# A change to a kernel

A Trainium2 kernel in raw Bass. Each change is traced through the code before it is run; then its result is given, and at the end why.

## The inputs

From the reference program:

~~~python
D_MODEL = 1024
BATCH = 1
SEQ = 1024
DEPTH = 2
DEC_BATCH = 8
DEC_SEQ = 4
PAST_LEN = 2048
PAGE_SIZE = 128
HEAD_DIM = 64
A_HEADS = 4
A_KV_HEADS = 2
IDX_HEADS = 4
IDX_DIM = 64
TOPK_MAX = 256
Q_BLOCK = 128
B_HEADS = 4
B_DK = 64
B_DV = 64
C_HEADS = 4
C_PATTERNS = ((128, 1), (512, 4), (2048, 16))
C_MAX_WINDOW = 2048
D_HEADS = 4
RET_DECAY_BASE = 5.0
ROPE_BASE = 10000.0
LIN_CHUNK = 64
N_BUCKETS = 32
MAX_DISTANCE = 2048
D_FF = -(-8 * D_MODEL // (3 * 256)) * 256
EPS = 1e-6
NEG_BIG = -1e30
F_FLOOR = 1e-30
D_IN = sum(w for _, w in IN_SPLITS)
MIX_WIDTH = (A_HEADS + C_HEADS + D_HEADS) * HEAD_DIM + B_HEADS * B_DV
kernel_name = 'hymba_style_dsa_hgrn2_dilated_retention_step'
F32 = jnp.float32
_drawn_inputs = setup_inputs
def setup_inputs(seed: int = 0) -> dict:
    key = jax.random.key(seed)
    ks = jax.random.split(key, 20)
    n_pages = PAST_LEN // PAGE_SIZE
    n_used = DEC_BATCH * n_pages
    n_pool = n_used + (n_used + 3) // 4
    c_buf = min(C_MAX_WINDOW, PAST_LEN)
    nrm = lambda k, shape, s: s * jax.random.normal(k, shape, F32)
    page_table = jax.random.permutation(ks[7], n_pool)[:n_used].reshape(DEC_BATCH, n_pages).astype(jnp.int32)
    return {
        'x_prompt': nrm(ks[0], (BATCH, SEQ, D_MODEL), 1.0),
        'x_sample': nrm(ks[1], (DEC_BATCH, DEC_SEQ, D_MODEL), 1.0),
        'cache_a_kv': nrm(ks[2], (DEPTH, n_pool, PAGE_SIZE, 2, A_KV_HEADS, HEAD_DIM), 1.0),
        'cache_a_kidx': nrm(ks[3], (DEPTH, n_pool, PAGE_SIZE, IDX_DIM), 1.0),
        'cache_c_kv': nrm(ks[4], (DEPTH, DEC_BATCH, c_buf, 2, C_HEADS, HEAD_DIM), 1.0),
        'state_hgrn': nrm(ks[5], (DEPTH, DEC_BATCH, B_HEADS, B_DK, B_DV), 1.0),
        'state_ret': nrm(ks[6], (DEPTH, DEC_BATCH, D_HEADS, HEAD_DIM, HEAD_DIM), 1.0),
        'page_table': page_table,
        'norm_mix': 1.0 + nrm(ks[8], (DEPTH, D_MODEL), 0.05),
        'w_in': nrm(ks[9], (DEPTH, D_MODEL, D_IN), D_MODEL ** -0.5),
        'hgrn_lb_logits': nrm(ks[10], (DEPTH, B_HEADS * B_DK), 1.0),
        'hgrn_norm': 1.0 + nrm(ks[11], (DEPTH, B_DV), 0.05),
        'rel_bias': nrm(ks[12], (N_BUCKETS, A_HEADS + C_HEADS), 0.1),
        'w_out': nrm(ks[13], (DEPTH, MIX_WIDTH, D_MODEL), MIX_WIDTH ** -0.5),
        'norm_ffn': 1.0 + nrm(ks[14], (DEPTH, D_MODEL), 0.05),
        'w_gate': nrm(ks[15], (DEPTH, D_MODEL, D_FF), D_MODEL ** -0.5),
        'w_up': nrm(ks[16], (DEPTH, D_MODEL, D_FF), D_MODEL ** -0.5),
        'w_down': nrm(ks[17], (DEPTH, D_FF, D_MODEL), D_FF ** -0.5),
        'norm_final': 1.0 + nrm(ks[18], (D_MODEL,), 0.05),
    }
def setup_inputs(seed=0):
    import zlib
    import numpy as np
    out = dict(_drawn_inputs(seed))
    spreads = {}
    factors = {'rel_bias': 4.374}
    for name, (base, spread) in spreads.items():
        noise = np.random.default_rng([zlib.crc32(name.encode()), seed]).standard_normal(out[name].shape)
        drawn = base * np.exp(spread * noise) if base else spread * noise
        out[name] = jnp.asarray(drawn.astype(out[name].dtype))
    for name, factor in factors.items():
        out[name] = (out[name] * factor).astype(out[name].dtype)
    return out
~~~

## The kernel

This version passes the check below. Parts that the changes do not touch are left out, as marked.

~~~python
from contextlib import ExitStack
import math
import numpy as np
import concourse.bass as bass
from concourse import mybir
F32 = mybir.dt.float32
F32R = mybir.dt.float32r
BF16 = mybir.dt.bfloat16
U32 = mybir.dt.uint32
I32 = mybir.dt.int32
ALU = mybir.AluOpType
ACT = mybir.ActivationFunctionType
AX = mybir.AxisListType.X
P = 128
D = 1024
DEPTH = 2
SEQ = 1024
NB, NT = 8, 4
NS = NB * NT
TT = SEQ + NS
KR = D // P
NCH, CW = 3, TT // 3
TILES = SEQ // P
PAST, PAGE, NPAGE, POOL = 2048, 128, 16, 160
E = 64
H = 4
FF = 2816
FR = FF // P
TOPK = 256
EPS = 1e-6
NEG = -1e30
F_FLOOR = 1e-30
SW = PAST + NS
CK = 896
CW_KEYS = CK + NS
SLOT = 8 * 132
NSLOT = 4
J_A, J_B, J_CV, J_C, J_D, J_OUT, J_GU = 0, 7, 15, 17, 21, 29, 37
PART = 6
NPART, LASTR = FR // PART, FR % PART
PJ = 2 * PART + KR
NJOBS = J_GU + NPART * PJ + 2 * LASTR + KR
PROJ_JOBS = 7 + 8 + 6 + 8
_c = [0]
def _take(n):
    _c[0] += n
    return _c[0] - n
C_ONES, C_BD, C_ROT = _take(P), _take(P), _take(P)
C_LM = _take(8 * P)
C_ID = C_LM
C_QD, C_KD = _take(2 * P), _take(2 * P)
C_QDS, C_KDS = _take(2 * NT), _take(2 * NT)
C_EBD = _take(2 * 16)
C_REP = _take(P)
C_TOK = _take(NS)
C_TRI = _take(P)
C_SEQM = _take(NS)
C_NM = _take(NB)
C_BITF = _take(32)
NCONST = _c[0]
DECAYS = H * (P + NS)
LINE = 2180
XO, MIX, AQ, AV, BI, CR, CV, SC, SS, QZA, WORK = (
    0, 8448, 16896, 20064, 21252, 23556, 27780, 30084, 35332, 34308, 37412)
SQ, VAR = 8448, 16896
BR, WKEY, IQ, RELU, IQZ, IOWN, FLAGS = 0, 6336, 8448, 11616, 13664, 14176, 11616
IKB = [CR, CR + 2048, CR + 4096, BR]
NIK = len(IKB)
HALF = PAST // 2
KB = [WKEY, MIX, 14848]
SP, SPT = 10560, 12672
LOGITS = [[10560, 11584, 12608], [0, 1024, 2048]]
BIAS = [WKEY, 3072]
PTS = [[13632, 14656], [5120, 6144]]
QF, KG, TB, ATT_B, ATT_D = AQ, AQ + 2 * TT, WKEY, 12672, AQ
ZB = AQ
TW = [0, 528, 264, 128, 64, 32, 16, 8]
KT = SC
ST, SIN, VB, KTS, ATS = KT + 2048, KT + 3072, KT + 4096, KT + 6144, KT + 6400
DILB, CP, CPT, QZC = 7168, 0, 1024, 2304
CB = [AQ, AQ + 2 * CK, BI]
ROPE, DEC, DR, DV = CR, CR + 2 * TT, AQ, CV
MIXD = MIX + 6 * TT
HNH, HDH = 8448, 16896
HDL = HDH + PART * TT
WH = HDL + PART * TT
SIL = WH + NSLOT * 1024
HT = SIL + 3 * CW
INIT = 16896
SCO = [0, 384, 896, 1536, 2304, 3200]
def build(nc, xT, wjobs, gains, consts, bits_u, ropet, decays, onehot, linemask, relb, lblog, ptab,
          ikT, kT_pool, v_pool, ckT, cv, sh, sr,
          yT, akT, aikT, avP, avS, ckTo, cvP, cvS, hgP, hgS, rtP, rtS):
    ctx = ExitStack()
    with ctx:
        def sb(name, shape, dt=F32, stack=ctx):
            return stack.enter_context(nc.sbuf_tensor(name, shape, dt))
        with ExitStack() as once:
            Hn = sb("Hn", [P, KR, TT], F32, once)
            WS = sb("WS", [P, NSLOT, SLOT], F32, once)
            U = sb("U", [P, WORK], F32, once)
        HnR = sb("HnR", [P, KR, TT], F32R)
        WSR = sb("WSR", [P, NSLOT, SLOT], F32R)
        sb("U_0", [P, HNH])
        HNHR = sb("HNHR", [P, KR, TT], F32R)
        HDHR = sb("HDHR", [P, PART * TT], F32R)
        HDLR = sb("HDLR", [P, PART * TT], F32R)
        WHR = sb("WHR", [P, NSLOT, 1024], F32R)
        sb("U_1", [P, WORK - SIL])
        X = U[:, XO:XO + KR * TT].rearrange("p (r t) -> p r t", t=TT)
        CT = sb("CT", [P, NCONST])
        BITU = sb("BITU", [P, 32], U32)
        GN = sb("GN", [P, 2 * KR * DEPTH + KR + DEPTH])
        LBL = sb("LBL", [P, 2, DEPTH])
        LBS = sb("LBS", [P, DEPTH, 2])
        sm = sb("sm", [P, 160])
        smu = sb("smu", [P, 32], U32)
        dgt = sb("dgt", [P, 2, P])
        PT = sb("PT", [1, NB * NPAGE], I32)
        PS = ctx.enter_context(nc.psum_tensor("PS", [P, 8, 512], F32))
        PSF = PS[:, :, :].rearrange("p b n -> p (b n)")
        bline = nc.dram_tensor("bline", (8, LINE), F32, kind="Internal").ap()
        btile = nc.dram_tensor("btile", (8, P, SEQ), F32, kind="Internal").ap()
        bsamp = nc.dram_tensor("bsamp", (8, NT, SW), F32, kind="Internal").ap()
        xres = nc.dram_tensor("xres", (P, KR, TT), F32, kind="Internal").ap()
        bdil = nc.dram_tensor("bdil", (H, NT, CW_KEYS), F32, kind="Internal").ap()
        init_in = ctx.enter_context(nc.semaphore("init_in"))
        line_ps = ctx.enter_context(nc.semaphore("line_ps"))
        line_sb = ctx.enter_context(nc.semaphore("line_sb"))
        line_out = ctx.enter_context(nc.semaphore("line_out"))
        line_tab = ctx.enter_context(nc.semaphore("line_tab"))
        lb_step = ctx.enter_context(nc.semaphore("lb_step"))
        layer_done = ctx.enter_context(nc.semaphore("layer_done"))
        layer_go = ctx.enter_context(nc.semaphore("layer_go"))
        scrap = ctx.enter_context(nc.semaphore("scrap"))
        w_in = [ctx.enter_context(nc.semaphore(f"w_in{i}")) for i in range(NSLOT)]
        layer_sems = []
        def sem(name):
            s = ctx.enter_context(nc.semaphore(name))
            layer_sems.append(s)
            return s
        nrm_sq, nrm_sum, nrm_var, nrm_std, nrm_done = map(sem, ("nrm_sq", "nrm_sum", "nrm_var", "nrm_std", "nrm_done"))
        pj_ps, pj_ev = sem("pj_ps"), sem("pj_ev")
        out_dma, x_out, x_in = sem("out_dma"), sem("x_out"), sem("x_in")
        sc_ps, sc_relu, sc_acc = sem("sc_ps"), sem("sc_relu"), sem("sc_acc")
        iqz0, iqz = sem("iqz0"), sem("iqz")
        ik_in = [sem(f"ik_in{i}") for i in range(NB)]
        ss_ps, ss_relu, ss_wsel, ss_sum, ss_done = map(sem, ("ss_ps", "ss_relu", "ss_wsel", "ss_sum", "ss_done"))
        bi_in = [sem("bi_in0"), sem("bi_in1")]
        at_qk, at_add, at_max, at_exp, at_dg, at_tr, at_pt, at_pv, at_o = map(
            sem, ("at_qk", "at_add", "at_max", "at_exp", "at_dg", "at_tr", "at_pt", "at_pv", "at_o"))
        qz0, qz = sem("qz0"), sem("qz")
        kp_in = [sem("kp_in0"), sem("kp_in1"), sem("kp_in2")]
        vp_in = [sem("vp_in0"), sem("vp_in1"), sem("vp_in2")]
        as_k, as_qk, as_max, as_exp, as_dg, as_tr, as_pt, as_v, as_mix = map(
            sem, ("as_k", "as_qk", "as_max", "as_exp", "as_dg", "as_tr", "as_pt", "as_v", "as_mix"))
        wo_ps, wo_add = sem("wo_ps"), sem("wo_add")
        tab_in, st_in = sem("tab_in"), sem("st_in")
        g_act, g_rot, g_rotd = sem("g_act"), sem("g_rot"), sem("g_rotd")
        g_zero, g_qf, g_z, g_att, g_msk, g_msa, g_sat = map(
            sem, ("g_zero", "g_qf", "g_z", "g_att", "g_msk", "g_msa", "g_sat"))
        g_ready, g_tr, g_kn, g_kv, g_s, g_in, g_vb = map(
            sem, ("g_ready", "g_tr", "g_kn", "g_kv", "g_s", "g_in", "g_vb"))
        g_sin, g_skv, g_sst, g_o, g_sq, g_mean, g_cen, g_var, g_std, g_mix = map(
            sem, ("g_sin", "g_skv", "g_sst", "g_o", "g_sq", "g_mean", "g_cen", "g_var", "g_std", "g_mix"))
        gu_ps, gu_silu, gu_h = sem("gu_ps"), sem("gu_silu"), sem("gu_h")
        w_split, dn_ps, dn_add = sem("w_split"), sem("dn_ps"), sem("dn_add")
        sbias_in = sem("sbias_in")
        def cst(c, n):
            return CT[:, c:c + n]
        ident = cst(C_ID, P)
        def rows(base, n):
            return U[:, base:base + n * TT].rearrange("p (r t) -> p r t", t=TT)
        aq, iq, br, cr, dr = rows(AQ, 3), rows(IQ, 3), rows(BR, 6), rows(CR, 4), rows(DR, 6)
        na = U[:, AV:AV + 9 * 132].rearrange("p (i c) -> p i c", c=132)
        ncv = U[:, CV:CV + 9 * 256].rearrange("p (i c) -> p i c", c=256)
        nbi = U[:, BI:BI + 9 * 256].rearrange("p (i c) -> p i c", c=256)
        ndv = U[:, DV:DV + 9 * 256].rearrange("p (i c) -> p i c", c=256)
        mixall = rows(MIX, KR)
        mixa, mixb, mixc, mixd = (mixall[:, 2 * m:2 * m + 2, :] for m in range(4))
        kld, qed = Hn[:, 4:6, :], Hn[:, 6:8, :]
        scs = [U[:, SC + SCO[i - 2]:SC + SCO[i - 2] + (i + 1) * P] for i in range(2, TILES)]
        ss = U[0:NS, SS:SS + SW]
        def bc(ap, axis, n):
            dims = [list(q) for q in ap.ap]
            dims.insert(axis, [0, n])
            return bass.AP(ap.tensor, ap.offset, dims)
        def DG(u):
            return dgt[:, u % 2, :]
        MX, RS, RC = sm[:, 0:2], sm[:, 2:4], sm[:, 4:6]
        WQ = sm[:, 8:44].rearrange("p (i h) -> p i h", h=4)
        WCOL = sm[:, 44:45]
        CNT, NEED, CGT = sm[:, 45:52], sm[:, 52:59], sm[:, 59:66]
        GMIX, GFFN, HG = sm[:, 66:74], sm[:, 74:82], sm[:, 82:83]
        LB, OML = sm[:, 83:85], sm[:, 85:87]
        SMX, SRS, SRC = sm[:, 87:88], sm[:, 88:89], sm[:, 89:90]
        WSEL = sm[:, 96:128]
        THR, CAND, KEEP, SGN = smu[:, 0:7], smu[:, 7:14], smu[:, 14:21], smu[:, 21:28]
        THRF, CANDF = THR.bitcast(F32), CAND.bitcast(F32)
        GFIN = GN[:, 2 * KR * DEPTH:2 * KR * DEPTH + KR]
        def slot(j, n):
            return WS[:, j % NSLOT, 0:n]
        SLOT_SUM = [16 * ((NJOBS - 1 - i) // NSLOT + 1) for i in range(NSLOT)]
        def loaded(eng, L, j, more=0):
            eng.wait_ge(w_in[j % NSLOT], L * SLOT_SUM[j % NSLOT] + 16 * (j // NSLOT + 1) + more * 16)
# ... lines 206 to 219 left out
        for r in range(6):
            proj.append((J_D + r, "T", dr[:, r, :], 128))
        for r in range(2):
            proj.append((J_D + 6 + r, "N", ndv[:, :, r * P:(r + 1) * P], 128))
        PI, PA, PB, PCV, PC, PD = (range(0, 4), range(4, 7), range(7, 15), range(15, 17), range(17, 21),
                                   range(21, 29))
        PROJ_NO = {q[0]: n for n, q in enumerate(proj)}
        def ffn_place(j):
            p = min((j - J_GU) // PJ, NPART)
            return p, j - J_GU - p * PJ, PART if p < NPART else LASTR
        def job_floats(j):
            if j == J_A + 3:
                return 8 * 132
            if j < J_GU:
                return 1024
            _, i, n = ffn_place(j)
            return 1024 if i < 2 * n else n * P
        def slot_used(j):
            if j in PROJ_NO:
                return pj_ps, PROJ_NO[j] + 1
            if j < J_GU:
                return wo_ps, 3 * (j - J_OUT + 1)
            p, i, n = ffn_place(j)
            if i < 2 * n:
                return gu_ps, 3 * PART * p + 3 * (i // 2 + 1)
            return dn_ps, 3 * KR * p + 3 * (i - 2 * n) + 3
        UNITS = [(h, i) for h in range(H) for i in range(TILES)]
        GRP = [(i + 4) // 4 for _, i in UNITS]
        GT = [sum(GRP[:u]) for u in range(len(UNITS) + 1)]
        NU, NG = len(UNITS), GT[-1]
        STEPS_B = [(0, r, half) for r in range(2) for half in range(2)] + [
            (l, r, 0) for l in range(1, 8) for r in range(2)]
        STEPS_D = STEPS_B[0:4]
        NB_DVE = 12
        def att_units(k):
            at = (ATT_B, ATT_D)[k]
            return U[:, at:at + 4096].rearrange("p (r a c t) -> p r a c t", r=2, a=2, c=TILES)
        ats = U[0:NS, ATS:ATS + P].rearrange("p (h t) -> p h t", h=H)
        klt = U[:, KT:KT + 2048].rearrange("p (r c e) -> p r c e", r=2, c=TILES)
        sts = U[:, ST:ST + 1024].rearrange("p (c r e) -> p c r e", c=TILES, r=2)
        qf, kg, f0 = rows(QF, 2), rows(KG, 2), br[:, 2:4, :]
        blk = [f0]
        for l in range(1, 8):
            o = TB + 2 * sum(TW[1:l])
            blk.append(U[:, o:o + 2 * TW[l]].rearrange("p (r n) -> p r n", r=2))
        def queries(cols, l):
            if l == 0:
                return cols
            return cols.rearrange("p (n s w) -> p n s w", s=2, w=1 << (l - 1))[:, :, 1, :]
        def blocks(cols, l):
            return cols if l == 0 else cols.rearrange("p (n w) -> p n w", w=1 << (l - 1))
        block = ctx.enter_context(nc.Block())
        def pages(eng, L, pool_ap, dst, done, n, part=0):
            _, places = nc.values_load_multi_w_load_instructions(
                PT[0:1, n * NPAGE:(n + 1) * NPAGE], engines=bass.OrderedEngineSet([eng.engine]),
                min_val=0, max_val=POOL - 1)
            for p in range(NPAGE):
                o = dst + p * PAGE
                eng.dma_start(U[part:part + pool_ap.shape[1], o:o + PAGE],
                              pool_ap[bass.ds(places[p] + L * POOL, 1)].rearrange("a p n -> (a p) n")
                              ).then_inc(done, 16)
        @block.gpsimd
        def _(pool):
            with pool.Fori(0, DEPTH) as L:
                def load(j, n):
                    if j >= NSLOT:
                        pool.wait_ge(*slot_used(j - NSLOT))
                    pool.dma_start(slot(j, n), wjobs[bass.ds(L * NJOBS + j, 1), :, 0:n].rearrange(
                        "a p n -> (a p) n")).then_inc(w_in[j % NSLOT], 16)
                for j in range(NJOBS):
                    if j == J_D + 4:
                        pool.wait_ge(at_o, NU)
                        pool.memset(U[:, ATT_B:ATT_B + 4096], 0.0).then_inc(g_zero, 1)
                    load(j, job_floats(j))
                for i in range(NSLOT):
                    pool.wait_ge(w_in[i], L * SLOT_SUM[i] + SLOT_SUM[i])
                pool.sem_inc(scrap, 1)
                pool.drain().then_inc(layer_done, 1)
                pool.wait_ge(layer_go, L + 1)
                pool.sem_inc(scrap, 1)
        @block.sync
        def _(sp):
            for t, a in ((X, xT), (CT[:, :], consts), (BITU[:, :], bits_u), (GN[:, :], gains),
                         (LBL[:, :, :], lblog), (PT[:, :], ptab), (U[0:32, INIT:INIT + LINE], onehot),
                         (U[0:8, INIT + LINE:INIT + 2 * LINE], linemask),
                         (U[0:32, INIT + 2 * LINE:INIT + 2 * LINE + 8], relb)):
                sp.dma_start(t, a).then_inc(init_in, 16)
            sp.wait_ge(line_sb, 5)
            sp.dma_start(bline, U[0:8, INIT + 3 * LINE:INIT + 4 * LINE]).then_inc(line_out, 16)
            sp.wait_ge(line_out, 16)
            line = bline.tensor
            sp.dma_start(btile, bass.AP(line, 1155, [[LINE, 8], [-1, P], [1, SEQ]])).then_inc(line_tab, 16)
            sp.dma_start(bsamp[:, :, 0:PAST], bass.AP(line, 3, [[LINE, 8], [-1, NT], [1, PAST]])
                         ).then_inc(line_tab, 16)
            for n in range(NB):
                sp.dma_start(bsamp[:, :, PAST + n * NT:PAST + (n + 1) * NT],
                             bass.AP(line, PAST + 3, [[LINE, 8], [-1, NT], [1, NT]])).then_inc(line_tab, 16)
            sp.wait_ge(line_tab, 16 * 10)
            for h in range(H):
                src = bsamp[4 + h]
                sp.dma_start(bdil[h, :, 0:384].rearrange("t (j r) -> t j r", r=4),
                             src[:, 0:1536].rearrange("t (j r) -> t j r", r=16)[:, :, 0:4]).then_inc(line_tab, 16)
                sp.dma_start(bdil[h, :, 384:CW_KEYS], src[:, 1536:SW]).then_inc(line_tab, 16)
            sp.wait_ge(line_tab, 16 * 18)
            with sp.Fori(0, DEPTH) as L:
                outs = [0]
                def lay(a):
                    s = a[bass.ds(L, 1)]
                    return s.rearrange({3: "a p n -> (a p) n", 4: "a p r n -> (a p) r n"}[len(s.shape)])
                def store(dst, src):
                    sp.dma_start(dst, src).then_inc(out_dma, 16)
                    outs[0] += 1
                def bias_tile(h, at, buf, uses):
                    if h >= 2:
                        sp.wait_ge(at_add, uses + 8 * (h - 1))
                    sp.dma_start(U[:, buf + (h % 2) * SEQ:buf + (h % 2 + 1) * SEQ],
                                 btile[at]).then_inc(bi_in[h % 2], 16)
                sp.dma_start(xres, X).then_inc(x_out, 16)
                sp.dma_start(U[32:48, SS:SS + SW], bsamp[0:4].rearrange("h t s -> (h t) s")).then_inc(sbias_in, 16)
                for n in (0, 1, 2, 4, 5, 6, 3, 7):
                    if n == 3:
                        sp.wait_ge(nrm_done, 3)
                        sp.wait_ge(x_out, 16)
                    pages(sp, L, ikT, IKB[n % NIK], ik_in[n], n, n // NIK * 64)
                sp.wait_ge(pj_ev, 4 * len(PI))
                store(lay(aikT), iq[0:64, 2, :])
                store(lay(avP), na[:, 0:8, 0:P])
                store(lay(avS), na[0:NS, 8, 0:P])
                for n in (0, 2, 1):
                    if n == 1:
                        sp.wait_ge(ss_ps, 1)
                    pages(sp, L, kT_pool, KB[n], kp_in[n], n)
                sp.wait_ge(pj_ev, 4 * (PA[-1] + 1))
                store(lay(akT), aq[:, 2, :])
                sp.wait_ge(pj_ev, 4 * (PC[-1] + 1))
                store(lay(ckTo), cr[:, 2:4, :])
                store(lay(cvP), ncv[:, 0:8, :])
                store(lay(cvS), ncv[0:NS, 8, :])
                for n in range(3, NB):
                    sp.wait_ge(as_k, n - 2)
                    pages(sp, L, kT_pool, KB[n % 3], kp_in[n % 3], n)
                for n in (0, 1, 2, 4, 6):
                    if n == 0:
                        sp.wait_ge(as_k, 7)
                    elif n == 1:
                        sp.wait_ge(as_k, 8)
                    elif n > 2:
                        sp.wait_ge(as_v, n - 2)
                    pages(sp, L, v_pool, KB[n % 3], vp_in[n % 3], n)
                sp.wait_ge(as_v, 7)
                for h in range(H):
                    bias_tile(h, h, BIAS[0], 0)
                sp.wait_ge(at_o, NU)
                sp.dma_start(U[:, SIN:SIN + 1024], lay(sh)).then_inc(st_in, 16)
                sp.wait_ge(g_sst, 1)
                store(lay(hgP), U[:, ST + 7 * P:ST + 8 * P])
                store(lay(hgS), U[:, SIN:SIN + 1024])
                sp.wait_ge(g_mix, 1)
                sp.dma_start(U[64:80, DILB:DILB + CW_KEYS], bdil.rearrange("h t s -> (h t) s")).then_inc(sbias_in, 16)
                for h in range(H):
                    bias_tile(h, 4 + h, BIAS[1], NU)
                for n in range(NB):
                    if n >= 3:
                        sp.wait_ge(as_k, NB + n - 2)
                    sp.dma_start(U[:, CB[n % 3]:CB[n % 3] + 2 * CK],
                                 ckT[bass.ds(L * NB + n, 1)].rearrange("a p n -> (a p) n")).then_inc(kp_in[n % 3], 16)
                for n in range(NB):
                    if n < 3:
                        sp.wait_ge(as_k, NB + (7, 8, 8)[n])
                    else:
                        sp.wait_ge(as_v, NB + n - 2)
                    sp.dma_start(U[:, CB[n % 3]:CB[n % 3] + 2 * CK],
                                 cv[bass.ds(L * NB + n, 1)].rearrange("a p n -> (a p) n")).then_inc(vp_in[n % 3], 16)
                sp.wait_ge(out_dma, 144)
                sp.wait_ge(as_mix, 2)
                sp.dma_start(X, xres).then_inc(x_in, 16)
                sp.dma_start(U[:, ROPE:ROPE + 2 * TT], ropet).then_inc(tab_in, 16)
                sp.dma_start(U[:, DEC:DEC + DECAYS], decays).then_inc(tab_in, 16)
                sp.dma_start(U[:, SIN:SIN + 1024], lay(sr)).then_inc(st_in, 16)
                sp.wait_ge(g_sst, 2)
                store(lay(rtP), U[:, ST + 7 * P:ST + 8 * P])
                store(lay(rtS), U[:, SIN:SIN + 1024])
                sp.wait_ge(out_dma, 176)
                sp.wait_ge(layer_done, 4 * (L + 1))
                sp.sem_inc(scrap, 1)
                sp.sem_clear(range(layer_sems[0].num, layer_sems[-1].num + 1))
                sp.sem_inc(layer_go, 1)
            sp.wait_ge(nrm_done, 3)
            sp.dma_start(yT, Hn[:, :, :]).then_inc(out_dma, 16)
            sp.wait_ge(out_dma, 16)
        @block.tensor
        def _(pe):
# ... lines 412 to 417 left out
            def norm(k):
                for c in range(NCH):
                    pe.wait_ge(nrm_sq, k * NCH + c + 1)
                    for r in range(KR):
                        i = mm(PS[:, c, 0:CW], cst(C_ONES, P), U[:, SQ + r * TT + c * CW:SQ + r * TT + (c + 1) * CW],
                               start=r == 0, stop=r == KR - 1)
                    i.then_inc(nrm_sum, 1)
# ... lines 425 to 459 left out
            def score_sample():
                pe.wait_ge(sc_relu, 24)
                pe.wait_ge(iqz, 1)
                for p in range(NIK):
                    pe.wait_ge(ik_in[p], 16 * NPAGE)
                    pe.wait_ge(ik_in[p + 4], 16 * NPAGE)
                    q = U[:, IQZ + p * P:IQZ + (p + 1) * P]
                    for b in range(4):
                        mm(PS[:, b, :], q, U[:, IKB[p] + b * 512:IKB[p] + (b + 1) * 512],
                           start=p == 0, stop=p == NIK - 1)
                    i = mm(PS[:, 4, 0:NS], q, U[:, IOWN:IOWN + NS], start=p == 0, stop=p == NIK - 1)
                i.then_inc(ss_ps, 1)
                pe.wait_ge(ss_relu, 1)
                pe.wait_ge(ss_wsel, 1)
                for b in range(5):
                    w = 512 if b < 4 else NS
                    m = mm(PS[0:NS, b, 0:w], WSEL, U[:, BR + b * 512:BR + b * 512 + w],
                           start=True, stop=True)
                m.then_inc(ss_sum, 1)
            def attend(k, q_at, k_at, v_at):
                lg, pt = LOGITS[k], PTS[k]
                for s in range(-1, NU + 2):
                    if s + 1 < NU:
                        u = s + 1
                        h, i = UNITS[u]
                        n = (i + 1) * P
                        if u >= 2:
                            pe.wait_ge(at_add, k * NU + u - 1)
                        for o in range(0, n, 512):
                            w = min(512, n - o)
                            m = mm(PS[:, 2 * (u % 2) + o // 512, 0:w], q_at(h, i * P, P), k_at(h, o, w),
                                   start=True, stop=True)
                        m.then_inc(at_qk, 1)
                    if 1 <= s <= NU:
                        u = s - 1
                        h, i = UNITS[u]
                        pe.wait_ge(at_dg, k * NU + u + 1)
                        for g in range(GRP[u]):
                            G = GT[u] + g
                            if k * NG + G >= 2:
                                pe.wait_ge(at_pt, k * NG + G - 1)
                            for j in range(4 * g, min(4 * g + 4, i + 1)):
                                m = mm(PS[:, 4 + G % 2, (j % 4) * P:(j % 4 + 1) * P],
                                       U[:, lg[u % 3] + j * P:lg[u % 3] + (j + 1) * P],
                                       DG(u), start=True, stop=True)
                            m.then_inc(at_tr, 1)
                    if s >= 2:
                        u = s - 2
                        h, i = UNITS[u]
                        a = (h % 2) * 64
                        pe.wait_ge(at_pt, k * NG + GT[u + 1])
                        if k * NU + u >= 2:
                            pe.wait_ge(at_o, k * NU + u - 1)
                        for j in range(i + 1):
                            m = mm(PS[a:a + 64, 6 + u % 2, 0:P], v_at(h, j),
                                   U[:, pt[u % 2] + j * P:pt[u % 2] + (j + 1) * P], start=j == 0, stop=j == i)
                        m.then_inc(at_pv, 1)
            def sample_a():
                pe.wait_ge(pj_ev, 4 * (PC[-1] + 1))
                pe.wait_ge(qz, 1)
                for n in range(NB):
                    pe.wait_ge(kp_in[n % 3], 16 * NPAGE * (n // 3 + 1))
                    q = U[:, QZA + n * P:QZA + (n + 1) * P]
                    for b in range(4):
                        o = KB[n % 3] + b * 512
                        mm(PS[:, b, :], q, U[:, o:o + 512], start=n == 0, stop=False)
                    mm(PS[:, 4, 0:NS], q, aq[:, 2, SEQ:TT], start=n == 0, stop=False).then_inc(as_k, 1)
                pe.wait_ge(sbias_in, 16)
                pe.wait_ge(ss_done, 2)
                for b in range(5):
                    w = 512 if b < 4 else NS
                    m = mm(PS[:, b, 0:w], CT[0:48, C_REP:C_REP + P], U[0:48, SS + b * 512:SS + b * 512 + w],
                           start=False, stop=True)
                m.then_inc(as_qk, 1)
                pe.wait_ge(as_dg, 1)
                pt = SPT
                for b in range(5):
                    if b == 4:
                        pe.wait_ge(as_pt, 1)
                    for j in range(4 * b, min(4 * b + 4, 17)):
                        w = P if j < 16 else NS
                        m = mm(PS[0:w, 4 + b % 4, (j % 4) * P:(j % 4 + 1) * P],
                               U[:, SP + j * P:SP + j * P + w], DG(0), start=True, stop=True)
                    m.then_inc(as_tr, 1)
                pe.wait_ge(as_pt, 5)
                mm(PS[:, 1, 0:P], na[0:NS, 8, 0:P], U[0:NS, pt + 16 * P:pt + 17 * P], start=True, stop=False,
                   skip_group_check=True)
                for n in range(NB):
                    pe.wait_ge(vp_in[n % 3], 16 * NPAGE * (n // 3 + 1))
                    out = PS[:, 1, 0:P].rearrange("p (h t) -> p h t", h=H)[:, :, n * NT:(n + 1) * NT]
                    for j in range(NPAGE):
                        pj = U[:, pt + j * P:pt + (j + 1) * P].rearrange("p (h t) -> p h t", h=H)
                        o = KB[n % 3] + j * P
                        m = mm(out, U[:, o:o + P], pj[:, :, n * NT:(n + 1) * NT], start=False,
                               stop=j == NPAGE - 1, skip_group_check=True)
                    m.then_inc(as_v, 1)
            def sample_c():
                pe.wait_ge(at_o, 2 * NU)
                pe.wait_ge(qz, 2)
                for n in range(NB):
                    pe.wait_ge(kp_in[n % 3], 16 * NPAGE * (3, 3, 2)[n % 3] + 16 * (n // 3 + 1))
                    for hp in range(2):
                        q = U[:, QZC + hp * 1152 + n * P:QZC + hp * 1152 + (n + 1) * P]
                        o = CB[n % 3] + hp * CK
                        f = n == 0 and hp == 0
                        mm(PS[:, 0, :], q, U[:, o:o + 512], start=f, stop=False)
                        mm(PS[:, 1, 0:384], q, U[:, o + 512:o + CK], start=f, stop=False, skip_group_check=True)
                        m = mm(PS[:, 1, 384:384 + NS], q, cr[:, 2 + hp, SEQ:TT], start=False, stop=False,
                               skip_group_check=True)
                    m.then_inc(as_k, 1)
                rep = CT[64:80, C_REP:C_REP + P]
                mm(PS[:, 1, 384:384 + NS], CT[0:NS, C_REP:C_REP + P], CT[0:NS, C_SEQM:C_SEQM + NS],
                   start=False, stop=False, skip_group_check=True).then_inc(as_qk, 1)
                pe.wait_ge(as_qk, 2)
                pe.wait_ge(sbias_in, 32)
                mm(PS[:, 0, :], rep, U[64:80, DILB:DILB + 512], start=False, stop=True)
                mm(PS[:, 1, 0:384], rep, U[64:80, DILB + 512:DILB + CK], start=False, stop=True, skip_group_check=True)
                mm(PS[:, 1, 384:384 + NS], rep, U[64:80, DILB + CK:DILB + CW_KEYS], start=False, stop=True,
                   skip_group_check=True).then_inc(as_qk, 1)
                pe.wait_ge(as_dg, 2)
                pt = CPT
                for b in range(2):
                    for j in range(4 * b, 4 * b + 4):
                        w = P if j < 7 else NS
                        m = mm(PS[0:w, 4 + b, (j % 4) * P:(j % 4 + 1) * P],
                               U[:, CP + j * P:CP + j * P + w], DG(0), start=True, stop=True)
                    m.then_inc(as_tr, 1)
                pe.wait_ge(as_pt, 7)
                for hp in range(2):
                    mm(PS[:, 6 + hp, 0:64], ncv[0:NS, 8, hp * P:(hp + 1) * P],
                       U[0:NS, pt + 7 * P + hp * 64:pt + 7 * P + hp * 64 + 64], start=True, stop=False,
                       skip_group_check=True)
                for n in range(NB):
                    pe.wait_ge(vp_in[n % 3], 16 * NPAGE * (3, 3, 2)[n % 3] + 16 * (n // 3 + 1))
                    for hp in range(2):
                        out = PS[:, 6 + hp, 0:64].rearrange("p (h t) -> p h t", h=2)[:, :, n * NT:(n + 1) * NT]
                        for j in range(7):
                            pj = U[:, pt + j * P + hp * 64:pt + j * P + hp * 64 + 64].rearrange(
                                "p (h t) -> p h t", h=2)
                            o = CB[n % 3] + j * 256 + hp * P
                            m = mm(out, U[:, o:o + P], pj[:, :, n * NT:(n + 1) * NT], start=False,
                                   stop=j == 6, skip_group_check=True)
                    m.then_inc(as_v, 1)
            def project_out(L):
                pe.wait_ge(g_mix, 2)
                for m in range(KR):
                    loaded(pe, L, J_OUT + m)
                    w = slot(J_OUT + m, 1024).rearrange("p (k c) -> p k c", c=P)
                    for c in range(NCH):
                        u = 3 * m + c
                        if u >= 6:
                            pe.wait_ge(wo_add, u - 5)
# ... lines 612 to 620 left out
                def o_at(h, c):
                    a, r = (h % 2) * 64, h // 2
                    return PS[a:a + 64, 2 * r + c // 4, (c % 4) * P:(c % 4 + 1) * P]
                def keys(l, a, r):
                    return Hn[a:a + 64, 2 + r, :] if k == 1 else kg[a:a + 64, r, :]
                def quer(l, a, r):
                    return Hn[a:a + 64, r, :] if k == 1 else (br if l == 0 else qf)[a:a + 64, r, :]
                def transposes(r):
                    for c in range(TILES):
                        m = pe.transpose(PS[:, 6 + c // 4, (c % 4) * P:(c % 4 + 1) * P], kl[:, r, c * P:(c + 1) * P],
                                         ident)
                    m.then_inc(g_tr, 1)
                def values(r):
                    for c in range(TILES):
                        for a in range(2):
                            h = a + 2 * r
                            m = mm(o_at(h, c), nbd[:, c, h * 64:(h + 1) * 64], att[:, r, a, c, :],
                                   start=c % 4 == 0, stop=False, skip_group_check=True)
                def products(r):
                    for c in range(TILES):
                        for a in range(2):
                            h = a + 2 * r
                            m = mm(PS[a * 64:a * 64 + 64, 5 - r, c * 64:(c + 1) * 64],
                                   klt[:, r, c, a * 64:a * 64 + 64], nbd[:, c, h * 64:(h + 1) * 64],
                                   start=True, stop=True, skip_group_check=True)
                    m.then_inc(g_kv, 1)
# ... lines 647 to 720 left out
            def head_mean(k, src, ready, done, times):
                pe.wait_ge(*ready)
                pe.wait_ge(g_sst, k + 1)
                for r in range(2):
                    for c in range(NCH):
                        m = mm(PS[:, 3 * r + c, 0:CW], cst(C_BD, P), src[:, r, c * CW:(c + 1) * CW],
                               start=True, stop=True)
                m.then_inc(done, 1)
            def rotate():
                pe.wait_ge(pj_ev, 4 * PROJ_JOBS)
                for u in range(12):
                    r, c = divmod(u, NCH)
                    if u >= 4:
                        pe.wait_ge(g_rotd, u - 3)
                    mm(PS[:, u % 4, 0:CW], cst(C_ROT, P), dr[:, r, c * CW:(c + 1) * CW],
                       start=True, stop=True).then_inc(g_rot, 1)
            def split_products(out, w, x, n):
                for k in range(n):
                    wh, wl = w(k)
                    xh, xl = x(k)
                    mm(out, wh, xh, start=k == 0, stop=False)
                    mm(out, wh, xl, start=False, stop=False)
                    i = mm(out, wl, xh, start=False, stop=k == n - 1)
                return i
            def halves(j):
                hi = WHR[:, j % NSLOT, :]
                lo = WSR[:, j % NSLOT, 0:1024]
                return lambda k: (hi[:, k * P:(k + 1) * P], lo[:, k * P:(k + 1) * P])
            def ffn_part(f, n):
                for r in range(n):
                    jg, ju = J_GU + 2 * r, J_GU + 2 * r + 1
                    pe.wait_ge(w_split, f * PJ + 2 * r + 2)
                    for c in range(NCH):
                        t = 3 * r + c
                        if r == 0:
                            pe.wait_ge(nrm_done, NCH + c + 1)
                            pe.wait_ge(dn_add, f * (3 * KR) + (3 * KR - 3 if c == 0 else 3 * KR))
                        pe.wait_ge(gu_h, f * (3 * PART) + t + 1)
                        def x(k):
                            return HNHR[:, k, c * CW:(c + 1) * CW], HnR[:, k, c * CW:(c + 1) * CW]
                        for b, j in enumerate((jg, ju)):
                            i = split_products(PS[:, 2 * (t % 3) + b, 0:CW], halves(j), x, KR)
                        i.then_inc(gu_ps, 1)
                pe.wait_ge(gu_h, f * (3 * PART) + 3 * n + 3)
                for m in range(KR):
                    j = J_GU + 2 * n + m
                    pe.wait_ge(w_split, f * PJ + 2 * n + m + 1)
                    if m >= 2:
                        pe.wait_ge(dn_add, f * (3 * KR) + 3 * KR + 3 * (m - 1))
                    for c in range(NCH):
                        def x(k):
                            o = k * TT + c * CW
                            return HDHR[:, o:o + CW], HDLR[:, o:o + CW]
                        split_products(PS[:, 3 * (m % 2) + c, 0:CW], halves(j), x, n).then_inc(dn_ps, 1)
            with pe.Fori(0, DEPTH) as L:
                norm(0)
                pe.wait_ge(nrm_done, 3)
                project(L, PI)
                score_prompt()
                score_sample()
                pe.wait_ge(ss_done, 1)
                for group in (PA, PB, PCV, PC):
                    project(L, group)
                def qa(h, o, w):
                    a = (h // 2) * 64
                    return aq[a:a + 64, h % 2, o:o + w]
                def ka(h, o, w):
                    a = (h // 2) * 64
                    return aq[a:a + 64, 2, o:o + w]
                sample_a()
                pe.wait_ge(as_mix, 1)
                attend(0, qa, ka, lambda h, j: na[:, j, (h // 2) * 64:(h // 2) * 64 + 64])
                pe.wait_ge(at_o, NU)
                gla(0, STEPS_B)
                head_mean(0, rows(ZB, 2), (g_sq, 1), g_mean, 1)
                pe.wait_ge(g_var, 1)
                def qc(h, o, w):
                    a = (h % 2) * 64
                    return cr[a:a + 64, h // 2, o:o + w]
                def kc(h, o, w):
                    a = (h % 2) * 64
                    return cr[a:a + 64, 2 + h // 2, o:o + w]
                pe.wait_ge(g_mix, 1)
                attend(1, qc, kc, lambda h, j: ncv[:, j, h * 64:(h + 1) * 64])
                sample_c()
                pe.wait_ge(as_mix, 2)
                project(L, PD)
                rotate()
                pe.wait_ge(g_rotd, 12)
                gla(1, STEPS_D)
                head_mean(1, mixd, (g_o, 2), g_mean, 2)
                head_mean(1, Hn[:, 0:2, :], (g_sq, 2), g_mean, 3)
                project_out(L)
                norm(1)
                with pe.Fori(0, NPART) as f:
                    ffn_part(f, PART)
                ffn_part(NPART, LASTR)
                pe.drain().then_inc(layer_done, 1)
                pe.wait_ge(layer_go, L + 1)
                pe.sem_inc(scrap, 1)
            norm(0)
        @block.scalar
        def _(act):
            def copy(out, in_):
                return act.activation(out, in_, ACT.Copy)
            act.wait_ge(init_in, 9 * 16)
            act.wait_ge(line_out, 16)
            act.wait_ge(lb_step, 1)
            act.activation(sm[:, 132:136], sm[:, 132:136], ACT.Exp).then_inc(lb_step, 1)
            def norm(k):
                for c in range(NCH):
                    act.activation(U[:, SQ:SQ + KR * TT].rearrange("p (r t) -> p r t", t=TT)[:, :, c * CW:(c + 1) * CW],
                                   X[:, :, c * CW:(c + 1) * CW], ACT.Square).then_inc(nrm_sq, 1)
                for c in range(NCH):
                    act.wait_ge(nrm_var, k * NCH + c + 1)
                    v = U[:, VAR + c * CW:VAR + (c + 1) * CW]
                    act.activation(v, v, ACT.Sqrt).then_inc(nrm_std, 1)
            def project(nos):
                for n in nos:
                    j, kind, dst, nc_ = proj[n]
                    act.wait_ge(pj_ps, n + 1)
# ... lines 842 to 866 left out
            def diag_rows(base, h):
                return U[:, base + h * 32:base + h * 32 + 1056].rearrange("p (n c) -> p n c", c=132)[:, :, 0:NT]
            def sample_cols(row):
                return row[:, SEQ:TT].rearrange("p (n t) -> p n t", t=NT)
            def spread_iq():
                act.wait_ge(iqz0, 1)
                for h in range(H):
                    a = (h % 2) * 64
                    for g in range(2):
                        copy(diag_rows(IQZ + g * 4 * NT, h)[g * 64:g * 64 + 64, 0:4],
                             sample_cols(iq[:, h // 2, :])[a:a + 64, g * 4:g * 4 + 4])
                for g in range(2):
                    i = copy(U[g * 64:g * 64 + 64, IOWN:IOWN + NS], iq[0:64, 2, SEQ:TT])
                i.then_inc(iqz, 1)
# ... lines 881 to 891 left out
            def attend(k):
                lg, pt = LOGITS[k], PTS[k]
                for s in range(NU + 2):
                    if s < NU:
                        h, i = UNITS[s]
                        n = (i + 1) * P
                        act.wait_ge(at_max, k * NU + s + 1)
                        l = U[:, lg[s % 3]:lg[s % 3] + n]
                        act.activation(l, l, ACT.Exp, bias=MX[:, s % 2:s % 2 + 1],
                                       accum_out=RS[:, s % 2:s % 2 + 1]).then_inc(at_exp, 1)
                    if 1 <= s <= NU:
                        u = s - 1
                        h, i = UNITS[u]
                        if u >= 2:
                            act.wait_ge(at_pv, k * NU + u - 1)
                        for g in range(GRP[u]):
                            G = GT[u] + g
                            act.wait_ge(at_tr, k * NG + G + 1)
                            w = P * (min(4 * g + 4, i + 1) - 4 * g)
                            copy(U[:, pt[u % 2] + g * 512:pt[u % 2] + g * 512 + w], PS[:, 4 + G % 2, 0:w]
                                 ).then_inc(at_pt, 1)
                    if s >= 2:
                        u = s - 2
                        h, i = UNITS[u]
                        a = (h % 2) * 64
                        act.wait_ge(at_pv, k * NU + u + 1)
                        copy((mixa, mixc)[k][a:a + 64, h // 2, i * P:(i + 1) * P], PS[a:a + 64, 6 + u % 2, 0:P]
                             ).then_inc(at_o, 1)
            def sample(L, k):
# ... lines 921 to 936 left out
                if k == 0:
                    for n in (3, 5, 7):
                        act.wait_ge(as_v, n - 2)
                        pages(act, L, v_pool, KB[n % 3], vp_in[n % 3], n)
                act.wait_ge(as_v, NB * (k + 1))
                for h in range(H):
# ... lines 943 to 988 left out
            def gates(f, n):
                for t in range(3 * n):
                    act.wait_ge(gu_ps, f * (3 * PART) + t + 1)
                    act.activation(U[:, SIL + (t % 3) * CW:SIL + (t % 3 + 1) * CW], PS[:, 2 * (t % 3), 0:CW],
                                   ACT.Silu).then_inc(gu_silu, 1)
# ... lines 994 to 1060 left out
            def halve(hi, lo, x):
                v.tensor_copy(hi, x)
                v.drain()
                return tt(out=lo, in0=x, in1=hi.bitcast(F32), op=ALU.subtract)
# ... lines 1065 to 1165 left out
            def attend(k):
                lg, bi = LOGITS[k], BIAS[k]
                def diagonal(u):
                    v.wait_ge(at_exp, k * NU + u + 1)
                    v.reciprocal(RC[:, u % 2:u % 2 + 1], RS[:, u % 2:u % 2 + 1])
                    v.drain()
                    ts(DG(u), ident, RC[:, u % 2:u % 2 + 1], None, ALU.mult).then_inc(at_dg, 1)
                for s in range(NU + 1):
                    if s < NU:
                        h, i = UNITS[s]
                        n = (i + 1) * P
                        if i == 0:
                            v.wait_ge(bi_in[h % 2], 16 * (2 * k + h // 2 + 1))
                        v.wait_ge(at_qk, k * NU + s + 1)
                        if s >= 3:
                            v.wait_ge(at_tr, k * NG + GT[s - 2])
                        l = U[:, lg[s % 3]:lg[s % 3] + n]
                        o = 1024 * (s % 2)
                        stt(out=l, in0=PSF[:, o:o + n], scalar=E ** -0.5,
                            in1=U[:, bi + (h % 2) * SEQ + SEQ - n:bi + (h % 2) * SEQ + SEQ],
                            op0=ALU.mult, op1=ALU.add).then_inc(at_add, 1)
                        v.drain()
                        if k == 0 and i >= 2:
                            tt(out=l, in0=l, in1=scs[i - 2], op=ALU.add)
                            v.drain()
                        v.tensor_reduce(MX[:, s % 2:s % 2 + 1], l, AX, ALU.max)
                        v.drain()
                        ts(MX[:, s % 2:s % 2 + 1], MX[:, s % 2:s % 2 + 1], -1.0, None, ALU.mult).then_inc(at_max, 1)
                    if s >= 1:
                        diagonal(s - 1)
# ... lines 1196 to 1210 left out
            def add_out():
                v.wait_ge(x_in, 16)
                for m in range(KR):
                    for c in range(NCH):
                        u = 3 * m + c
                        v.wait_ge(wo_ps, u + 1)
                        xx = X[:, m, c * CW:(c + 1) * CW]
                        tt(out=xx, in0=PS[:, u % 6, 0:CW], in1=xx, op=ALU.add).then_inc(wo_add, 1)
# ... lines 1219 to 1253 left out
            def decay_b():
                v.wait_ge(g_act, 2)
                for r in range(2):
                    ts(f0[:, r, :], f0[:, r, :], OML[:, r:r + 1], LB[:, r:r + 1], ALU.mult, ALU.add)
                v.drain()
                ts(f0, f0, F_FLOOR, None, ALU.max)
# ... lines 1260 to 1262 left out
                def mask(l, rows_, groups):
                    m = CT[0:rows_, C_LM + l * P:C_LM + l * P + rows_].bitcast(I32)
                    return bc(queries(m, l), 1, groups)
                def diagonal(s, r, half):
                    v.wait_ge(g_att, s + 1)
                    v.copy_predicated(att[:, r, :, 4 * half:4 * half + 4, :],
                                      bc(bc(cst(C_ID, P).bitcast(I32), 1, 4), 1, 2),
                                      PSF[:, 1024 * (s % 3):1024 * (s % 3 + 1)].rearrange(
                                          "p (a c t) -> p a c t", a=2, c=4)).then_inc(g_msk, 1)
                def level(s, l, r):
                    cols = att[:, r].rearrange("p a c t -> p (a c) t")
                    w = 1 << (l - 1)
                    v.copy_predicated(cols.rearrange("p g (n s w) -> p g n s w", s=2, w=w)[:, :, :, 1, :],
                                      mask(l, P, 16),
                                      PSF[:, 1024 * (s % 3):1024 * (s % 3 + 1)].rearrange(
                                          "p (g n w) -> p g n w", g=16, w=w)).then_inc(g_msk, 1)
                def update(l, r):
                    w, n = 1 << (l - 1), TT if l < 3 else SEQ
                    qs, ks = (x[:, r, 0:n].rearrange("p (n s w) -> p n s w", s=2, w=w) for x in (qf, kg))
                    b = blk[l - 1][:, r, 0:n // w]
                    tt(out=qs[:, :, 1, :], in0=qs[:, :, 1, :], in1=bc(b[:, 0::2], 2, w), op=ALU.mult)
                    tt(out=ks[:, :, 0, :], in0=ks[:, :, 0, :], in1=bc(b[:, 1::2], 2, w), op=ALU.mult
                       ).then_inc(g_z, 1)
# ... lines 1286 to 1391 left out
            def split_weights(L, f, i, n):
                j = J_GU + i
                loaded(v, L, j, f * (PJ // NSLOT))
                halve(WHR[:, j % NSLOT, 0:n], WSR[:, j % NSLOT, 0:n], slot(j, n)
                      ).then_inc(w_split, 1)
# ... lines 1397 to 1458 left out
def _bucket(dist):
    max_exact = 16
    d = np.maximum(dist, 0)
    df = np.maximum(d, 1).astype(np.float32)
    large = max_exact + (np.log(df / np.float32(max_exact)) / np.float32(math.log(2048 / max_exact))
                         * np.float32(16)).astype(np.int32)
    return np.where(d < max_exact, d, np.minimum(large, 31))
# ... lines 1466 to 1523 left out
def _columns():
# ... lines 1525 to 1531 left out
    jobs = {
# ... lines 1533 to 1536 left out
        J_CV: [r("cv", a, 128) for a in (0, 128)],
        J_D: [r(n, a, 128) for n in ("dq", "dk", "dg", "dv") for a in (0, 128)],
    }
    return jobs
def _layout(inp):
    f = np.float32
    W = np.zeros((DEPTH, NJOBS, P, SLOT), f)
# ... lines 1544 to 1575 left out
    return {
        "xT": xT, "wjobs": W.reshape(DEPTH * NJOBS, P, SLOT), "gains": gains, "consts": ct, "bits_u": bits,
        "ropet": rope, "decays": decays, "onehot": onehot, "linemask": line, "relb": inp["rel_bias"], "lblog": lbl,
        "ptab": inp["page_table"].reshape(1, -1), "ikT": ikT, "kT_pool": kv[:, :, 0].transpose(0, 2, 1),
        "v_pool": kv[:, :, 1], "ckT": ckT, "cv": cv, "sh": st(inp["state_hgrn"]), "sr": st(inp["state_ret"]),
    }
_OUTS = [("yT", (P, KR, TT)), ("akT", (DEPTH, P, TT)), ("aikT", (DEPTH, E, TT)), ("avP", (DEPTH, P, 8, P)),
         ("avS", (DEPTH, NS, P)), ("ckTo", (DEPTH, P, 2, TT)), ("cvP", (DEPTH, P, 8, 256)), ("cvS", (DEPTH, NS, 256)),
         ("hgP", (DEPTH, P, P)), ("hgS", (DEPTH, P, 1024)), ("rtP", (DEPTH, P, P)), ("rtS", (DEPTH, P, 1024))]
def kernel(**inputs):
# ... lines 1586 to 1590 left out
    args = [nc.dram_tensor(k, a.shape, mybir.dt.from_np(a.dtype), kind="ExternalInput").ap()
            for k, a in arrays.items()]
    args += [nc.dram_tensor(k, s, F32, kind="ExternalOutput").ap() for k, s in _OUTS]
# ... lines 1594 to 1613 left out
~~~

## The check

Each version is built for the chip and then run in the instruction-level simulator with its race detector on. The run must end, and the outputs must be finite and agree with the reference within bounds. A version can fail by a data race, a semaphore race, a deadlock, NaN or inf, wrong values, a read of memory that it has not written, or a refusal by the build. The simulator fills memory that was never written with NaN and refuses most reads of bytes that still belong to an earlier tile.

## Change 1, to the kernel above

~~~diff
--- before.py
+++ after.py
@@ -133,6 +133,7 @@
         layer_done = ctx.enter_context(nc.semaphore("layer_done"))
         layer_go = ctx.enter_context(nc.semaphore("layer_go"))
         scrap = ctx.enter_context(nc.semaphore("scrap"))
+        kq_in = ctx.enter_context(nc.semaphore("kq_in"))
         w_in = [ctx.enter_context(nc.semaphore(f"w_in{i}")) for i in range(NSLOT)]
         layer_sems = []
         def sem(name):
@@ -290,6 +291,10 @@
                     if j == J_D + 4:
                         pool.wait_ge(at_o, NU)
                         pool.memset(U[:, ATT_B:ATT_B + 4096], 0.0).then_inc(g_zero, 1)
+                    if j == J_D + 2:
+                        for n in (3, 5, 7):
+                            pool.wait_ge(as_k, n - 2)
+                            pages(pool, L, kT_pool, KB[n % 3], kq_in, n)
                     load(j, job_floats(j))
                 for i in range(NSLOT):
                     pool.wait_ge(w_in[i], L * SLOT_SUM[i] + SLOT_SUM[i])
@@ -355,7 +360,7 @@
                 store(lay(ckTo), cr[:, 2:4, :])
                 store(lay(cvP), ncv[:, 0:8, :])
                 store(lay(cvS), ncv[0:NS, 8, :])
-                for n in range(3, NB):
+                for n in (4, 6):
                     sp.wait_ge(as_k, n - 2)
                     pages(sp, L, kT_pool, KB[n % 3], kp_in[n % 3], n)
                 for n in (0, 1, 2, 4, 6):
@@ -514,11 +519,14 @@
                             m = mm(PS[a:a + 64, 6 + u % 2, 0:P], v_at(h, j),
                                    U[:, pt[u % 2] + j * P:pt[u % 2] + (j + 1) * P], start=j == 0, stop=j == i)
                         m.then_inc(at_pv, 1)
-            def sample_a():
+            def sample_a(L):
                 pe.wait_ge(pj_ev, 4 * (PC[-1] + 1))
                 pe.wait_ge(qz, 1)
                 for n in range(NB):
-                    pe.wait_ge(kp_in[n % 3], 16 * NPAGE * (n // 3 + 1))
+                    if n in (3, 5, 7):
+                        pe.wait_ge(kq_in, L * (48 * NPAGE) + 8 * NPAGE * (n - 1))
+                    else:
+                        pe.wait_ge(kp_in[n % 3], 16 * NPAGE * (1 + (n > 3)))
                     q = U[:, QZA + n * P:QZA + (n + 1) * P]
                     for b in range(4):
                         o = KB[n % 3] + b * 512
@@ -557,7 +565,7 @@
                 pe.wait_ge(at_o, 2 * NU)
                 pe.wait_ge(qz, 2)
                 for n in range(NB):
-                    pe.wait_ge(kp_in[n % 3], 16 * NPAGE * (3, 3, 2)[n % 3] + 16 * (n // 3 + 1))
+                    pe.wait_ge(kp_in[n % 3], 16 * NPAGE * (2, 2, 1)[n % 3] + 16 * (n // 3 + 1))
                     for hp in range(2):
                         q = U[:, QZC + hp * 1152 + n * P:QZC + hp * 1152 + (n + 1) * P]
                         o = CB[n % 3] + hp * CK
@@ -787,7 +795,7 @@
                 def ka(h, o, w):
                     a = (h // 2) * 64
                     return aq[a:a + 64, 2, o:o + w]
-                sample_a()
+                sample_a(L)
                 pe.wait_ge(as_mix, 1)
                 attend(0, qa, ka, lambda h, j: na[:, j, (h // 2) * 64:(h // 2) * 64 + 64])
                 pe.wait_ge(at_o, NU)
~~~

### Trace

1. The diff, hunk by hunk.
 - Hunk 1 allocates semaphore `kq_in` before `w_in`, outside `layer_sems`.
 - Hunk 2: at `j == J_D + 2` (23) the gpsimd queue waits `as_k` 1, 3, 5 and issues K pages n = 3, 5, 7 into `KB[0]`, `KB[2]`, `KB[1]`, all with `kq_in`.
 - Hunk 3: sync keeps K pages n = 4, 6.
 - Hunk 4: `sample_a(L)` waits `kq_in` for odd n from 3 up, and `kp_in` with new counts otherwise.
 - Hunk 5: `sample_c` lowers the `kp_in` base to (2, 2, 1).
 - Hunk 6: the call passes `L`.

2. Allocation and clearing. Is `kq_in` cleared at the layer end while the wait assumes that it grows? The clear covers `range(layer_sems[0].num, layer_sems[-1].num + 1)`, and `kq_in` is created before that list. It therefore keeps its value, and the wait adds `L * (48 * NPAGE)` = 768L. One layer adds 3 sets × 16 pages × 16 = 768. The bases agree: 0, then 768. About 108 semaphores are named in all, against the 256 on the core, of which some are reserved.

3. The counts of `kp_in`. In sample_a, slot 0 gets n = 0 and 6, slot 1 gets n = 1 and 4, and slot 2 gets n = 2. The waits are 256 for n = 0, 1, 2 and 512 for n = 4, 6, from `1 + (n > 3)`. Totals after part A are 512, 512, 256, which is `16 * NPAGE * (2, 2, 1)[n % 3]`. In sample_c, n = 0 waits 512 + 16, n = 3 waits 512 + 32, n = 5 waits 256 + 32 and n = 7 waits 512 + 48. Those match one DMA of 16 per visit. The `vp_in` base stays (3, 3, 2), and the V loads did not move. The counts hold.

4. Can the gpsimd queue deadlock? Before the new code it issues loads 21 and 22, which need `slot_used(17)` and `slot_used(18)`, the `pj_ps` increments of group PC. Group PC needs jobs 17 to 20, which are already issued. `sample_a` starts after `pj_ev` covers PC and needs no job from 23 on. `as_k` ≥ 1 comes from n = 0. `as_k` ≥ 3 comes from n = 2, loaded by sync. `as_k` ≥ 5 needs n = 3 (gpsimd, already issued) and n = 4 (sync, at `as_k` ≥ 2). The tensor queue passes n = 7 after the last set. Jobs 23 and later are needed only by `project(L, PD)` and after. No cycle shows.

5. Is the page table in place when gpsimd reads `PT`? That queue has no printed wait on `init_in`. `pages` comes after `wait_ge(as_k, 1)`, however. `as_k` comes from tensor work behind `pj_ev`, and the ScalarE part of the projection follows `act.wait_ge(init_in, 9 * 16)`. The 144 covers all nine loads, `PT` among them. The chain closes it.

6. Are buffers overwritten while still read?
 - n = 3 overwrites `KB[0]` after `as_k` ≥ 1, so the n = 0 matmuls are done.
 - n = 4 overwrites `KB[1]` after 2, and n = 5 overwrites `KB[2]` after 3.
 - n = 6 overwrites `KB[0]` after 4, and n = 7 overwrites `KB[1]` after 5.
 - V set 0 waits 7 and V set 1 waits 8.
 - V set 2 follows those on sync, after n = 5 was read.
 The Trainium skill's tensor engine page says that matmuls complete in program order, so the increment on the last matmul covers the four before it. The write-after-read side holds.

7. Legality. The gpsimd queue can issue a plain DRAM to SBUF copy of [128, 128] fp32, with no transpose and no PSUM. The engine passed to `pages` selects the register loads through `eng.engine`, so the values are loaded on gpsimd itself. The later memset of `ATT_B` still waits `at_o` ≥ NU. Nothing there fails.

8. Does each `kq_in` wait name only its own DMAs? Take L = 0.
 - gpsimd sees `as_k` ≥ 1 and issues the 16 pages of n = 3, each adding 16 to `kq_in`.
 - It then executes `wait_ge(as_k, 3)`. The third increment is on the n = 2 matmul, which needs only sync's `kp_in[2]`. Nothing here waits for n = 3 to land.
 - gpsimd next issues the 16 pages of n = 5, again on `kq_in`.
 - The tensor queue, past n = 2, waits `kq_in` ≥ 8·16·2 = 256 and reads `KB[0]`.
 At that moment 32 DMAs can be in flight, able to add 512 together. If n = 3 has landed 240 of its 256 and the first pages of n = 5 supply 16, the wait passes while part of `KB[0]` still holds sequence 0's keys.

9. Does the shared gpsimd queue save this? The skill's DMA page says that two DMAs through one queue are not ordered in completion. It warns that when two in flight share one semaphore, a count for the earlier can be filled by the later one's engine completions, and it asks for one semaphore per in-flight slot. Issue order therefore closes nothing. The wait of 256 can be met by different increments.

10. A middle and the last trip. n = 7 is issued at `as_k` ≥ 5, which the n = 4 matmul gives, while n = 5 may still be landing. The wait for n = 5 is 512, and n = 7 can add to it: the same fault. The wait for n = 7 is 768, the full total of the layer, so it is exact. In layer 1 the waits 1024 and 1280 repeat the ambiguity, and 1536 is exact.

11. Was this hazard present under the old names? n = 3 used `kp_in[0]`, whose next user, n = 6, waits `as_k` ≥ 4, which comes after the n = 3 wait was consumed. n = 5 used `kp_in[2]` and n = 7 used `kp_in[1]`. No semaphore had two page sets in flight. The single name `kq_in` removes that separation.

12. Weighing. Counts, bases, buffer reuse, queue progress and the page table all close. What stays open is `pe.wait_ge(kq_in, ...)` for n = 3, met first, and then for n = 5. The missing order between n = 5's increments and n = 3's wait holds on any timing, although actual stale reads depend on it. The unordered read of `KB[0]` is only the consequence. The forecast is a semaphore race at the n = 3 wait of layer 0. The omitted parts of `sample` are not needed for this.

Verdict before the run: it fails with a semaphore race (chance of passing: 7 in 100).

### Result

The version failed with a semaphore race.

~~~text
SemaphoreRace: Pool (I-649) increments semaphore 109:kq_in from 256 to 272 and is not ordered after PE (I-7571)'s wait for it >= 256, which can be met by Pool (I-391) (incremented it to 16), Pool (I-398) (incremented it to 32), Pool (I-405) (incremented it to 48), Pool (I-412) (incremented it to 64), Pool (I-419) (incremented it to 80), Pool (I-426) (incremented it to 96), Pool (I-433) (incremented it to 112), Pool (I-440) (incremented it to 128), Pool (I-447) (incremented it to 144), Pool (I-454) (incremented it to 160), Pool (I-461) (incremented it to 176), Pool (I-468) (incremented it to 192), Pool (I-475) (incremented it to 208), Pool (I-482) (incremented it to 224), Pool (I-489) (incremented it to 240), Pool (I-496) (incremented it to 256) and also by Pool (I-398) (incremented it to 32), Pool (I-405) (incremented it to 48), Pool (I-412) (incremented it to 64), Pool (I-419) (incremen
~~~

## Trying a fix

Step 8 found it: Pool I-649, raising kq_in from 256 to 272, is the first page of n = 5, unordered with PE I-7571's wait for n = 3. Step 10's n = 5 wait shares the slip. The repair gives each odd set its own semaphore, keeping the gpsimd loads.

~~~diff
--- before.py
+++ after.py
@@ -134,5 +134,5 @@
         layer_go = ctx.enter_context(nc.semaphore("layer_go"))
         scrap = ctx.enter_context(nc.semaphore("scrap"))
-        kq_in = ctx.enter_context(nc.semaphore("kq_in"))
+        kq_in = [ctx.enter_context(nc.semaphore(f"kq_in{i}")) for i in range(3)]
         w_in = [ctx.enter_context(nc.semaphore(f"w_in{i}")) for i in range(NSLOT)]
         layer_sems = []
@@ -295,5 +295,5 @@
                         for n in (3, 5, 7):
                             pool.wait_ge(as_k, n - 2)
-                            pages(pool, L, kT_pool, KB[n % 3], kq_in, n)
+                            pages(pool, L, kT_pool, KB[n % 3], kq_in[n // 2 - 1], n)
                     load(j, job_floats(j))
                 for i in range(NSLOT):
@@ -525,5 +525,5 @@
                 for n in range(NB):
                     if n in (3, 5, 7):
-                        pe.wait_ge(kq_in, L * (48 * NPAGE) + 8 * NPAGE * (n - 1))
+                        pe.wait_ge(kq_in[n // 2 - 1], L * (16 * NPAGE) + 16 * NPAGE)
                     else:
                         pe.wait_ge(kp_in[n % 3], 16 * NPAGE * (1 + (n > 3)))
~~~

Sets 3, 5 and 7 map to indices 0, 1 and 2. Each semaphore gains 256 per layer, so waits of 256 and 512 need every page of one set. The next layer's increments follow layer_go, after the earlier wait. Two more semaphores fit. New risks are the uncleared counts over layers and a fault hidden behind the first one, perhaps in left-out lines; the printed buffer and kp_in orders hold, so a pass is likely. Chance of passing: 90 in 100.

The patched version passed the check.

The run confirms that one semaphore for each odd set removes the race, with the gpsimd loads still in place; the patched version was not run on a chip. The patch cures the fault and adds no wait. It gives up only two more semaphores, for 110 in all. The same edit mends the n = 5 wait of step 10, which no run tested alone. No other printed place needs mending.

## Why change 1 failed

The deciding rule is the checker's: an increment that a wait did not count is safe if ordered after the wait, or after the increments that it counted. Before the change, the next user of each `kp_in` semaphore was issued behind an `as_k` count that follows the wait.

A chip would be exposed too: the DMA page reports stale reads on trn2 from such sharing. That timing was not run.

The trace in hindsight. Step 8 decided it and step 9 gave the rule; both hold.

Recounted: 16 pages × 16 = 256 per set and 768 per layer; `kp_in` ends part A at 512, 512, 256; the printed names make 9 + 1 + 4 + 94 = 108 semaphores; layer 1 waits 1024, 1280, 1536.

Step 5 leans on unprinted ScalarE eviction lines for `pj_ev`. Step 10's second fault, n = 7 filling n = 5's wait, is not named by the message, and the patched version lacks it. The pass of the patched version supports, in the simulator only, the `kp_in` bases, queue progress, page table and buffer reuse of steps 3 to 6.

To carry over. When several sets of DMAs share one semaphore, check for each wait whether a later set's increments are ordered after that wait, or after the increments that it counts. If they are ordered after neither, a cumulative count does not identify the set. Give the sets separate semaphores, or issue the later set behind the wait or behind the landing of the earlier set.
